# A change to a kernel

A Trainium2 kernel in Tile. Each change is traced through the code before it is run; then its result is given, and at the end why.

## The inputs

From the reference program:

~~~python
D_MODEL = 1024
BATCH = 1
SEQ = 512
DEPTH = 1
DEC_BATCH = 8
DEC_SEQ = 4
PAST_LEN = 4096
PAGE_SIZE = 128
BR_WIDTH = D_MODEL
N_BRANCH = 4
SSD_HEAD_DIM = 64
SSD_HEADS = BR_WIDTH // SSD_HEAD_DIM
SSD_GROUPS = 2
SSD_STATE = 128
SSD_CONV = 4
SSD_CONV_DIM = BR_WIDTH + 2 * SSD_GROUPS * SSD_STATE
S5_GROUP = 16
S5_GROUPS = BR_WIDTH // S5_GROUP
S5_STATE = 64
ML_HEADS = 4
ML_HEAD_DIM = BR_WIDTH // ML_HEADS
MEM_TOKENS = 256
XA_HEADS = 4
XA_HEAD_DIM = BR_WIDTH // XA_HEADS
CHUNK = 64
EPS = 1e-6
IN_SIZES = (BR_WIDTH, SSD_CONV_DIM, SSD_HEADS, BR_WIDTH, BR_WIDTH, BR_WIDTH, BR_WIDTH, BR_WIDTH,
            ML_HEADS, ML_HEADS, BR_WIDTH, BR_WIDTH, BR_WIDTH, BR_WIDTH, N_BRANCH * D_MODEL)
D_IN = sum(IN_SIZES)
kernel_name = 'hybrid_ssd_s5_mlstm_memxattn_step'
_first_inputs = setup_inputs
_narrow_inputs = setup_inputs
~~~

The reference program's inputs, by name, type and shape:

~~~text
x_prompt: float32 [1, 512, 1024]
x_sample: float32 [8, 4, 1024]
mem_prompt: float32 [1, 256, 1024]
cache_mem_k: float32 [1, 8, 256, 4, 256]
cache_mem_v: float32 [1, 8, 256, 4, 256]
state_ssd_conv: float32 [1, 8, 3, 1536]
state_ssd: float32 [1, 8, 16, 64, 128]
state_s5_re: float32 [1, 8, 64, 64]
state_s5_im: float32 [1, 8, 64, 64]
state_mlstm_c: float32 [1, 8, 4, 256, 256]
state_mlstm_n: float32 [1, 8, 4, 256]
state_mlstm_m: float32 [1, 8, 4]
norm_in: float32 [1, 1024]
w_in: float32 [1, 1024, 15896]
b_gate: float32 [1, 4096]
b_igate: float32 [1, 4]
b_fgate: float32 [1, 4]
ssd_conv_w: float32 [1, 4, 1536]
ssd_conv_b: float32 [1, 1536]
ssd_dt_bias: float32 [1, 16]
ssd_a_log: float32 [1, 16]
ssd_d: float32 [1, 16]
ssd_norm: float32 [1, 1024]
s5_a_re: float32 [1, 64, 64]
s5_a_im: float32 [1, 64, 64]
s5_log_dt: float32 [1, 64]
s5_b_re: float32 [1, 64, 64, 16]
s5_b_im: float32 [1, 64, 64, 16]
s5_c_re: float32 [1, 64, 16, 64]
s5_c_im: float32 [1, 64, 16, 64]
s5_d: float32 [1, 1024]
s5_glu_w: float32 [1, 1024, 1024]
s5_glu_b: float32 [1, 1024]
ml_norm: float32 [1, 4, 256]
mem_norm: float32 [1, 1024]
w_mem_kv: float32 [1, 1024, 2048]
w_down: float32 [1, 4, 1024, 1024]
w_out: float32 [1, 1024, 1024]
final_norm: float32 [1024]
~~~

## The kernel

This version passes the check below. Parts that the changes do not touch are left out, as marked.

~~~python
from contextlib import ExitStack
import concourse.bass as bass
import concourse.tile as tile
from concourse import mybir
from concourse.masks import make_identity
from concourse._compat import with_exitstack
F32 = mybir.dt.float32
F32R = mybir.dt.float32r
AF = mybir.ActivationFunctionType
ALU = mybir.AluOpType
AX = mybir.AxisListType
PSUM = bass.MemoryType.PSUM
MUL, ADD, SUB, MAX, MIN = ALU.mult, ALU.add, ALU.subtract, ALU.max, ALU.min
P = 128
D = 1024
TP = 512
NB = 8
TS = 32
NT = TP + TS
HALF = NT // 2
NK = D // P
EPS = 1e-6
NEG = -1.0e30
GSQ = (0.7978845608028654 * 0.044715) ** 0.5
C_Z_SSD, C_XBC, C_DT, C_U, C_Z_S5 = 0, 1024, 2560, 2576, 3600
C_Q, C_K, C_V, C_I, C_F, C_O, C_Z_ML = 4624, 5648, 6672, 7696, 7700, 7704, 8728
C_QX, C_ZX, C_G = 9752, 10776, 11800
@with_exitstack
def hybrid_kernel(ctx: ExitStack, tc: tile.TileContext, I, O):
    nc = tc.nc
    V, G, S, T = nc.vector, nc.gpsimd, nc.scalar, nc.tensor
    dma = nc.sync.dma_start
    cst = ctx.enter_context(tc.tile_pool(name="cst", bufs=1))
    wp = ctx.enter_context(tc.tile_pool(name="wp", bufs=2))
    psg = ctx.enter_context(tc.tile_pool(name="psg", bufs=2, space=PSUM))
    pst = ctx.enter_context(tc.tile_pool(name="pst", bufs=4, space=PSUM))
    def ctile(shape, name, dt=F32):
        return cst.tile(shape, dt, name=name, tag=name)
    def bank(name="bk"):
        return pst.tile([P, 512], F32, name=name, tag="bk")
    def bc(ap, axis, n):
        ap = ap.unsqueeze(axis)
        shape = list(ap.shape)
        shape[axis] = n
        return ap.to_broadcast(shape)
    def copy(eng, out, in_):
        if eng is S:
            S.copy(out, in_)
        else:
            eng.tensor_copy(out, in_)
    def tt(eng, out, a, b, op):
        eng.tensor_tensor(out, a, b, op)
    def stt(out, a, s, b, op0, op1):
        V.scalar_tensor_tensor(out, a, s, b, op0, op1)
    def cmul(e1, e2, outr, outi, ar, ai, br, bi, t1, t2):
        tt(e1, outr, ar, br, MUL)
        tt(e2, t1, ai, bi, MUL)
        tt(e1, outr, outr, t1, SUB)
        tt(e2, outi, ar, bi, MUL)
        tt(e1, t2, ai, br, MUL)
        tt(e2, outi, outi, t2, ADD)
    st0 = ctx.enter_context(ExitStack())
    x0 = st0.enter_context(tc.tile_pool(name="x0", bufs=2, side="right", reuse_waits="tile"))
    def load(w):
        raw = wp.tile([P, NK, P], F32, name="raw", tag="raw", bufs=3)
        dma(raw, w.rearrange("(k p) c -> p k c", p=P))
        return raw
    def wcols(c0):
        return I["w_in"][0][:, c0:c0 + P]
    xn, qraw = [], []
    QL = (2, 3, 4)
    nrow = x0.tile([P, D], F32, name="nrow", tag="nrow", bufs=1)
    for c in range(5):
        xt = x0.tile([P if c < 4 else TS, D], F32, name="xt", tag=f"xt{c}", bufs=1)
        dma(xt, I["x_prompt"][0, c * P:(c + 1) * P, :] if c < 4 else I["x_sample"].rearrange("b t d -> (b t) d"))
        xn.append(xt)
        if c == 0:
            dma(nrow, I["norm_in"].to_broadcast([P, D]))
        if c in QL:
            qraw.append(load(wcols(C_QX + len(qraw) * P)))
    ident = ctile([P, P], "ident")
    make_identity(nc, ident)
# ... lines 83 to 88 left out
    def exp_pow(out, x):
        p = x.shape[0]
        e = ecol[0:p, :]
        while len(e.shape) < len(x.shape):
            e = e.unsqueeze(1)
        tt(G, out, e.to_broadcast(list(x.shape)), x, ALU.pow)
    def rsqrt_col(out, ss, scale):
        p, n = ss.shape
        G.tensor_scalar(out, ss, scale, EPS, MUL, ADD)
        tt(G, out, out, nhalf[0:p, :].to_broadcast([p, n]), ALU.pow)
    mneg = ctile([P, P], "mneg")
# ... lines 100 to 126 left out
    kst = [cst.tile([P, 2, NT], F32R, name=f"kst{q}", tag=f"st{q}") for q in range(4)]
    merged = ctile([P, NK, NT], "merged")
    x2, o2 = (xh, xl), (oh, ol)
    ev = ctx.enter_context(tc.tile_pool(name="ev", bufs=2))
    def halves(t):
        return t.rearrange("p (a t) -> p a t", a=2)
    def unit(w, op, perm=False, raw=None, cols=HALF, nh=2, apart=False, later=False, cuts=None):
        if raw is None:
            raw = load(w)
        hi = wp.tile([P, NK, P], F32R, name="whi", tag="whi")
        lo = wp.tile([P, NK, P], F32R, name="wlo", tag="wlo")
        rv, hv, lv = raw, hi, lo
        if perm:
            rv = raw.rearrange("p k (g c) -> p k g c", c=16)
            hv = hi.rearrange("p k (c g) -> p k g c", g=8)
            lv = lo.rearrange("p k (c g) -> p k g c", g=8)
        S.copy(hv, rv)
        tt(V, lv, rv, hv.bitcast(F32), SUB)
        ps = psg.tile([P, 2, 512], F32, name="pu", tag="pu")
        xhi, xlo = op
        def part(rng):
            for k in range(NK):
                for wt, xt, first in ((hi, xhi, k == 0), (hi, xlo, False), (lo, xhi, False)):
                    last = k == NK - 1 and wt is lo
                    for a in rng:
                        c0, c1 = cuts[a] if cuts else (a * cols, (a + 1) * cols)
                        T.matmul(ps[:, a, 0:c1 - c0], wt[:, k, :], xt[:, k, c0:c1], start=first, stop=last)
        if later:
            return ps, part
        for rng in ([(a,) for a in range(nh)] if apart else (range(nh),)):
            part(rng)
        return ps
    def zgate(pool, c0, tag="zz", bufs=None):
        pu = unit(wcols(c0), x2)
        z = pool.tile([P, NT], F32, name="zz", tag=tag, bufs=bufs)
        S.activation(halves(z), pu[:, :, 0:HALF], AF.Tanh, scale=0.5)
        stt(halves(z), halves(z), 1.0, pu[:, :, 0:HALF], ADD, MUL)
        return z
    def put(hv, lv, v, scale):
        S.activation(hv, v, AF.Copy, scale=scale)
        stt(lv, v, scale, hv.bitcast(F32), MUL, SUB)
    def take(src, scale):
        for i in range(NK):
            put(oh[:, i, :], ol[:, i, :], src[i], scale)
    def gate_down(k, first=False, ahead=2, place=None):
        gq = []
        def gate(i):
            pg = unit(wcols(C_G + k * D + i * P), x2)
            g = place(i) if place else ev.tile([P, NT], F32, name="gt", tag="gt")
            S.activation(halves(g), pg[:, :, 0:HALF], AF.Tanh, scale=0.5, bias=colh("b_gate", k * NK + i))
            gq.append(g)
        for i in range(ahead):
            gate(i)
            yield
        for i in range(NK):
            g = gq[i]
            pd = unit(I["w_down"][0, k][:, i * P:(i + 1) * P], o2)
            if first:
                stt(halves(merged[:, i, :]), halves(g), 1.0, pd[:, :, 0:HALF], ADD, MUL)
            else:
                stt(halves(g), halves(g), 1.0, pd[:, :, 0:HALF], ADD, MUL)
                tt(G, merged[:, i, :], merged[:, i, :], g, ADD)
            yield i + 1
            if i + ahead < NK:
                gate(i + ahead)
                yield
    def step(gen, n=1):
        for _ in range(n):
            next(gen, None)
    early = []
    EC, NE, ECUT = 1, 2, ((0, 256), (256, NT))
    for c in range(5):
        n = P if c < 4 else TS
        sq = x0.tile([P, D], F32, name="sq", tag="sq")
        ss = x0.tile([P, 1], F32, name="ss", tag="ss")
        S.activation(sq[0:n], xn[c], AF.Square, accum_out=ss[0:n])
        r = x0.tile([P, 1], F32, name="r", tag="r")
        rsqrt_col(r[0:n], ss[0:n], 1.0 / D)
        stt(xn[c], xn[c], r[0:n], nrow[0:n], MUL, MUL)
        if c < 4:
# ... lines 207 to 214 left out
            if c == EC:
                for i in range(NE):
                    early.append(unit(None, x2, raw=qraw[i], later=True, cuts=ECUT))
                    early[i][1]((0,))
        else:
# ... lines 220 to 227 left out
    xp0 = xp0c.enter_context(tc.tile_pool(name="xp0", bufs=1, side="left", reuse_waits="tile"))
    rowA = xp0.tile([116, P], F32, name="rowA", tag="rowA")
    r0 = 0
    offs = {}
    for nm, n in (("b_gate", 32), ("mem_norm", 8), ("ssd_conv_w", 48), ("ssd_conv_b", 12),
                  ("ssd_norm", 8), ("s5_glu_b", 8)):
        src = I[nm][0]
# ... lines 235 to 247 left out
    rowB = xp0.tile([40, P], F32, name="rowB", tag="rowB")
# ... lines 249 to 257 left out
    def col(nm, i):
        o = offs[nm] + i
        return colA[:, o:o + 1]
    def colh(nm, i):
        o = offs[nm] + i
        return colH[:, o:o + 1]
    xp0c.close()
    xac = ExitStack()
    xa = xac.enter_context(tc.tile_pool(name="xa", bufs=1, side="right", reuse_waits="tile"))
    krow = [kst[i // 2][:, i % 2, 0:512].rearrange("p (r m) -> p r m", r=2) for i in range(NK)]
    vh, vl = (xa.tile([P, 2, D], F32R, name=n, tag=n) for n in ("vh", "vl"))
    qs = xa.tile([P, 8, TS], F32, name="qxs", tag="qxs")
    zs = xa.tile([P, 8, TS], F32, name="zxs", tag="zxs")
    for i in range(3):
# ... lines 272 to 278 left out
        else:
            pu = unit(wcols(C_QX + i * P), x2, raw=qraw[i])
            S.copy(halves(oh[:, i, :]), pu[:, :, 0:HALF])
            tt(V, halves(ol[:, i, :]), pu[:, :, 0:HALF], halves(oh[:, i, :].bitcast(F32)), SUB)
            V.tensor_copy(qs[:, i, :], pu[:, 1, 240:272])
    xmc = ExitStack()
    xm = xmc.enter_context(tc.tile_pool(name="xm", bufs=1, side="right", reuse_waits="tile"))
    mh = xm.tile([P, NK, 256], F32R, name="mh", tag="mh")
    mlo = xm.tile([P, NK, 256], F32R, name="mlo", tag="mlo")
    xm0c = ExitStack()
    xm0 = xm0c.enter_context(tc.tile_pool(name="xm0", bufs=1, side="right", reuse_waits="tile"))
    for c in range(2):
        xt = xm0.tile([P, D], F32, name="mt", tag="mt", bufs=2)
        dma(xt, I["mem_prompt"][0, c * P:(c + 1) * P, :])
        sc = xm0.tile([P, 2], F32, name="msc", tag="msc")
        sq = xm0.tile([P, D], F32, name="msq", tag="msq")
        S.activation(sq, xt, AF.Square, accum_out=sc[:, 0:1])
# ... lines 296 to 298 left out
        for hb in range(2):
# ... lines 300 to 304 left out
            f = xm0.tile([P, 4, P], F32, name="mf", tag="mf")
# ... lines 306 to 309 left out
    for i in range(3, NK):
        pu = unit(wcols(C_QX + i * P), x2)
        S.copy(halves(oh[:, i, :]), pu[:, :, 0:HALF])
        tt(V, halves(ol[:, i, :]), pu[:, :, 0:HALF], halves(oh[:, i, :].bitcast(F32)), SUB)
        V.tensor_copy(qs[:, i, :], pu[:, 1, 240:272])
    def mem_units():
        for i in range(16):
            pu = unit(I["w_mem_kv"][0][:, i * P:(i + 1) * P], (mh, mlo), cols=256, nh=1)
            src = xm.tile([P, 256], F32, name="vfm", tag="vfm", bufs=2)
            S.copy(src, pu[:, 0, 0:256])
# ... lines 320 to 326 left out
            mo = xm.tile([P, 2, P], F32, name="mo", tag="mo", bufs=2)
# ... lines 328 to 337 left out
    def mtemp(n):
        moff[0] += n
        assert moff[0] <= NK * NT
        return mflat[:, moff[0] - n:moff[0]]
    arow = mtemp(512)[0:32].rearrange("p (i n) -> p i n", i=4)
    bri = mtemp(1024).rearrange("p (r a c) -> p r a c", r=2, c=16)
# ... lines 344 to 351 left out
    for i, nm in enumerate(("re", "im")):
        s5_loads.append((arow[:, i, :], I["s5_a_" + nm][0].rearrange("(a b) n -> a (b n)", b=2)))
        s5_loads.append((bri[:, i], I["s5_b_" + nm][0].rearrange("(a b) n c -> (b n) a c", b=2)))
    for i, nm in enumerate(("re", "im")):
        for b in range(4):
            for g2 in range(2):
                s5_loads.append((crs[i][:, b, g2, :], I["s5_c_" + nm][0].rearrange("(b a h) c n -> b h a c n", b=4, h=2)[b, g2]))
        for q in range(2):
            s5_loads.append((hrs[:, i, q, :], I["state_s5_" + nm][0].rearrange("b (a h) n -> (b a) (h n)", h=2)[q * P:(q + 1) * P, :]))
    mu = mem_units()
    xk = xmc.enter_context(tc.tile_pool(name="xk", bufs=2, side="right", reuse_waits="tile"))
    pacc = pst.tile([P, 512], F32, name="pacc3", tag="bk")
    def scores(b, qm, kts):
        for dt in range(2):
            for h in range(4):
                T.matmul(pacc[32 * h:32 * h + 32, 0:256], qm[:, 2 * h + dt, :], kts[h][:, dt, :],
                         start=b == 0 and dt == 0, stop=b == 7 and dt == 1, tile_position=(0, 32 * h))
    held = None
    for b in range(NB):
        step(mu, 2)
        if held:
            scores(*held)
        qm = xk.tile([P, 8, TS], F32, name="qmx", tag="qmx")
        tt(G, qm, qs, bc(bmask[:, b, :], 1, 8), MUL)
        kb = xk.tile([P, 2, D], F32, name="kb", tag="kb")
# ... lines 377 to 380 left out
        for h in range(4):
            kt_ = xk.tile([P, 2, 256], F32, name="kbt", tag="kbt", bufs=6)
            kts.append(kt_)
            pb = bank("pkt")
            for dt in range(2):
# ... lines 386 to 392 left out
    xv = xac.enter_context(tc.tile_pool(name="xv", bufs=2, side="right", reuse_waits="tile"))
    xp = xac.enter_context(tc.tile_pool(name="xh", bufs=1, side="right", reuse_waits="tile"))
    sc = xv.tile([P, 2], F32, name="xss", tag="xss")
    V.tensor_reduce(sc[:, 0:1], pacc[:, 0:256], AX.X, MAX)
    V.tensor_scalar(sc[:, 0:1], sc[:, 0:1], -1.0 / 16.0, None, MUL)
    ps_ = xv.tile([P, 256], F32, name="pss", tag="pss", bufs=1)
    S.activation(ps_, pacc[:, 0:256], AF.Exp, scale=1.0 / 16.0, bias=sc[:, 0:1], accum_out=sc[:, 1:2])
    V.reciprocal(sc[:, 1:2], sc[:, 1:2])
    V.tensor_scalar(ps_, ps_, sc[:, 1:2], None, MUL)
# ... lines 402 to 404 left out
    pts = xv.tile([P, 2, P], F32, name="pts", tag="pts", bufs=1)
    V.tensor_copy(pts.rearrange("p m t -> p (m t)"), pb[:, 0:256])
    def heads_():
        for h in range(4):
            qrow = slice(2 * h, 2 * h + 2)
            qx = (oh[:, qrow], ol[:, qrow])
            pr_ = xp.tile([P, 4, 256], F32, name="prb", tag="prb", bufs=2)
            sc = xp.tile([P, 8], F32, name="xsc", tag="xsc", bufs=2)
            for hb in range(2):
# ... lines 414 to 422 left out
                for a in range(2):
                    c = 2 * hb + a
                    S.activation(pr_[:, c, :], pb[:, a * 256:(a + 1) * 256], AF.Exp, scale=1.0 / 16.0,
                                 bias=sc[:, c:c + 1], accum_out=sc[:, 4 + c:5 + c])
            V.reciprocal(sc[:, 4:8], sc[:, 4:8])
            for c in range(4):
                V.tensor_scalar(pr_[:, c, :], pr_[:, c, :], sc[:, 4 + c:5 + c], None, MUL)
            ph, pl = (xp.tile([P, 2, TP], F32R, name=n, tag=n) for n in ("ph", "pl"))
# ... lines 431 to 449 left out
    s5 = s5c.enter_context(tc.tile_pool(name="s5", bufs=1, side="left", reuse_waits="tile"))
    NV = 80
    def pt_(shape, name, dt=F32):
        return s5.tile(shape, dt, name=name, tag=name)
# ... lines 454 to 469 left out
    def s5_setup():
# ... lines 471 to 485 left out
        MAGIC = 12582912.0
# ... lines 487 to 573 left out
    pacc = pst.tile([P, 512], F32, name="pacc4", tag="bk")
    def s5_rot(q):
# ... lines 576 to 578 left out
        for m in range(6):
# ... lines 580 to 582 left out
            else:
                ts_ = [s5r.tile([P, 8 * n], F32, name="rt", tag=t) for t in ("sc1", "sc2")]
# ... lines 585 to 588 left out
    for b in range(NB):
        step(hd)
        step(su, 2)
        pm = xv.tile([P, 8, TS], F32, name="pmx", tag="qmx")
        tt(G, pm, pts.rearrange("p m (h t) -> p (m h) t", h=4), bc(bmask[:, b, :], 1, 8), MUL)
        vbs = []
        for m in range(2):
            vb = xv.tile([P, D], F32, name="vb", tag="vb")
            dma(vb, I["cache_mem_v"][0, b, m * P:(m + 1) * P].rearrange("p h d -> p (h d)"))
            vbs.append(vb)
        for m in range(2):
            for h in range(4):
                T.matmul(pacc[32 * h:32 * h + 32, 0:256], pm[:, 4 * m + h, :], vbs[m][:, h * 256:(h + 1) * 256],
                         start=b == 0 and m == 0, stop=b == 7 and m == 1, tile_position=(0, 32 * h))
    step(hd, 16)
    step(su, 4)
    stp = [cst.tile([P, 2, NT], F32, name=f"st{q}", tag=f"st{q}") for q in range(4)]
    stag = [stp[i // 2][:, i % 2] for i in range(NK)]
# ... lines 607 to 609 left out
    os2 = xv.tile([P, 256], F32, name="os2", tag="pss", bufs=1)
    V.tensor_copy(os2, pacc[:, 0:256])
    pb = bank("pxo")
    for dt in range(2):
        T.transpose(pb[:, dt * P:(dt + 1) * P], os2[:, dt * P:(dt + 1) * P], ident)
    yv = xv.tile([P, 8, TS], F32, name="yvx", tag="yvx", bufs=1)
    for dt in range(2):
        tt(V, yv.rearrange("p (h a) t -> p a h t", a=2)[:, dt], pb[:, dt * P:(dt + 1) * P].rearrange("p (h t) -> p h t", h=4),
           zs.rearrange("p (h a) t -> p a h t", a=2)[:, dt], MUL)
    put(oh[:, :, TP:NT], ol[:, :, TP:NT], yv, 0.5)
    xac.close()
    gd = gate_down(3, first=True)
    s5d = s5c.enter_context(tc.tile_pool(name="s5d", bufs=2, space=bass.MemoryType.DRAM))
    s5r = s5c.enter_context(tc.tile_pool(name="s5r", bufs=1, side="right", reuse_waits="tile"))
    kds = [s5d.tile([32, 4, 2, 240], F32, name=f"kd{i}", tag=f"kd{i}", bufs=1) for i in range(2)]
    kz = s5r.tile([P, 2, P], F32, name="kz", tag="kt")
    G.memset(kz, 0.0)
    for kd in kds:
        for a in range(4):
            dma(kd[:, a, :, 0:112], kz[32 * a:32 * a + 32, :, 0:112])
    def s5_in(f):
        pu = unit(wcols(C_U + f * P), x2, perm=True)
        uf = s5r.tile([P, 8, NV], F32, name="uf", tag="uf", bufs=1)
        G.memset(uf[:, 4:8, 0:8], 0.0)
        G.memset(uf[:, 0:4, 72:80], 0.0)
        S.copy(uf[:, :, 8:42], pu[:, 0, 0:272].rearrange("p (k s) -> p s k", s=8))
        S.copy(uf[:, :, 42:72], pu[:, 1, 0:240].rearrange("p (k s) -> p s k", s=8))
        us = pu[:, 1, 240:272].rearrange("p (b t) -> p t b", t=4)
        S.copy(uf[:, 0:4, 0:8], us)
        S.copy(uf[:, 4:8, 72:80], us)
        U = s5r.tile([P, 8, NV], F32, name="U", tag="U", bufs=3)
        ud = s5d.tile([8, P, NV], F32, name="ud", tag="ud")
        dma(ud.rearrange("q p k -> p q k")[:, ::-1], uf)
        dma(U, ud.rearrange("q (c g) k -> (q c) g k", g=8))
        return U
    def s5_mats(f):
        gs = slice(4 * f, 4 * f + 4)
        def e4(a, m):
            return bc(a[:, 0:m, gs].rearrange("p l a -> p a l"), 3, 16)
        bm = s5r.tile([P, 2, 4, 8, 16], F32, name="bm", tag="bm")
        q1 = s5r.tile([P, 4, 9, 16], F32, name="q1", tag="sc1")
        q2 = s5r.tile([P, 4, 9, 16], F32, name="q2", tag="sc2")
        bbrf, bbif = bc(bbr[:, gs, :], 2, 8), bc(bbi[:, gs, :], 2, 8)
        cmul(V, G, bm[:, 0], bm[:, 1], e4(pwr, 8), e4(pwi, 8), bbrf, bbif, q1[:, :, 0:8, :], q2[:, :, 0:8, :])
        cm = s5r.tile([P, 8, 9, 16], F32, name="cm", tag="cm", bufs=2)
        cmv = cm.rearrange("p (a b) l c -> p a b l c", b=2)
        ctrf, ctif = bc(ctr[:, gs, :], 2, 9), bc(cti[:, gs, :], 2, 9)
        q1 = s5r.tile([P, 4, 9, 16], F32, name="q1", tag="sc1")
        q2 = s5r.tile([P, 4, 9, 16], F32, name="q2", tag="sc2")
# ... lines 659 to 663 left out
        q1 = s5r.tile([P, 4, 9, 16], F32, name="q1", tag="sc1")
        q2 = s5r.tile([P, 4, 9, 16], F32, name="q2", tag="sc2")
# ... lines 666 to 670 left out
        bbs = s5r.tile([P, 4, 2, 16], F32, name="bbs", tag="bbs", bufs=2)
        for ri, src in enumerate((bbr, bbi)):
            for g2 in range(2):
                dma(bbs[64 * ri:64 * ri + 64, :, g2, :], src[64 * g2:64 * g2 + 64, gs])
        return bm, cm, bbs
    def s5_mats2(f, bm, cm, bbs):
        bt = s5r.tile([P, 2, 4, P], F32, name="bt", tag="bt")
        for ri in range(2):
            pb = bank("pbt")
            for a in range(4):
                T.transpose(pb[:, a * P:(a + 1) * P], bm[:, ri, a].rearrange("p l c -> p (l c)"), ident)
            S.copy(bt[:, ri].rearrange("p a n -> p (a n)"), pb)
        pk = bank("pk")
        for g2 in range(2):
            for a in range(4):
                T.matmul(pk[32 * a:32 * a + 32, g2 * P:(g2 + 1) * P], bbs[:, a].rearrange("p g c -> p (g c)"),
                         cm[:, 2 * a + g2, 0:8, :].rearrange("p l c -> p (l c)"), start=True, stop=True,
                         tile_position=(0, 32 * a))
        kt = s5r.tile([P, 2, P], F32, name="kt", tag="kt")
        S.copy(kt.rearrange("p g x -> p (g x)"), pk[:, 0:256])
        stt(kt[:, :, 0:16], bc(i16, 1, 2), dcol[:, f:f + 1], kt[:, :, 0:16], MUL, ADD)
        kd = kds[f % 2]
        for a in range(4):
            dma(kd[:, a, :, 112:240], kt[32 * a:32 * a + 32])
        tp = [s5r.tile([P, 4, P], F32, name="tp", tag=f"tp{g2}", bufs=2) for g2 in range(2)]
        for g2 in range(2):
            dma(tp[g2], bass.AP(tensor=kd.tensor, offset=kd.offset + g2 * (16 * 1920 + 240),
                                         ap=[[16, 8], [1920, 16], [480, 4], [1, P]]))
        return bt, cm, tp, ev_[f // 2][:, :, f % 2]
    def s5_scan(f, U, bt, E):
        gs = slice(4 * f, 4 * f + 4)
# ... lines 702 to 709 left out
        gr = s5r.tile([P, 4, 64], F32, name="gr", tag="gr")
        gi = s5r.tile([P, 4, 64], F32, name="gi", tag="gi")
        t1 = s5r.tile([P, 4, 64], F32, name="t1", tag="t1")
        t2 = s5r.tile([P, 4, 64], F32, name="t2", tag="t2")
# ... lines 714 to 723 left out
        hs_ = s5r.tile([P, 8, 73], F32, name="hs", tag="hs")
        hsv = hs_.rearrange("p (a b) k -> p a b k", b=2)
        G.memset(hs_[:, :, 8:9], 0.0)
        t1 = s5r.tile([P, 4, 64], F32, name="t1", tag="t1")
        t2 = s5r.tile([P, 4, 64], F32, name="t2", tag="t2")
        t3 = s5r.tile([P, 4, 64], F32, name="t3", tag="t3")
        t4 = s5r.tile([P, 4, 64], F32, name="t4", tag="t4")
# ... lines 731 to 744 left out
        t1 = s5r.tile([P, NB, 4], F32, name="s1", tag="t1")
        t2 = s5r.tile([P, NB, 4], F32, name="s2", tag="t2")
# ... lines 747 to 749 left out
        tt(V, hni, hni, vv[1][:, :, 64:72].rearrange("p a b -> p b a"), ADD)
        return hs_
    def s5_y(f, U, cm, tp, hs_):
        yj = s5r.tile([P, 8, 72], F32, name="yj", tag="uf")
        for hb in range(2):
            py = bank("py")
            for g4 in range(4):
                g = 4 * hb + g4
                for first, rows in ((True, U), (False, hs_)):
                    for q in range(2):
                        w = tp[g % 2][:, g // 2, 64 * q:64 * q + 64] if first else cm[:, g, 1 + 4 * q:5 + 4 * q, :].rearrange("p l c -> p (l c)")
                        T.matmul(py[64 * q:64 * q + 64, g4 * 72:(g4 + 1) * 72], w, rows[:, g, 0:72], start=first, stop=not first)
            S.copy(yj[:, 4 * hb:4 * hb + 4, :].rearrange("p g k -> p (g k)"), py[:, 0:288])
        yt = s5r.tile([P, 8, 72], F32, name="yt", tag="yt")
        yd = s5d.tile([P, 8, 72], F32, name="yd", tag="yd")
        dma(yd, yj)
        for j in range(8):
            dma(yt[:, j, :], bass.AP(tensor=yd.tensor, offset=yd.offset + j * 16 * 576, ap=[[72, 8], [576, 16], [1, 72]]))
        return yt
    def s5_out(f, yt):
        ga = stag[f]
        parts = ((yt[:, :, 8:72], ga[:, 0:TP].rearrange("p (j k) -> p j k", j=8), ga[:, 0:TP].rearrange("p (k j) -> p j k", j=8)),
                 (yt[:, 0:4, 0:8], ga[:, TP:NT].rearrange("p (t b) -> p t b", t=4), ga[:, TP:NT].rearrange("p (b t) -> p t b", t=4)))
        for y, t, _ in parts:
            S.activation(t, y, AF.Square, scale=GSQ)
            stt(t, t, 0.7978845608028654, y, ADD, MUL)
        S.activation(ga, ga, AF.Tanh)
        for y, t, _ in parts:
            stt(y, t, 1.0, y, ADD, MUL)
        for y, _, o in parts:
            S.copy(o, y)
    us_, yt = [s5_in(0)], None
    mt_ = s5_mats2(0, *s5_mats(0))
    step(gd)
    us_.append(s5_in(1))
    step(gd)
    for f in range(8):
        bt, cm, tp, E = mt_
        hs_ = s5_scan(f, us_[f], bt, E)
        if f < 7:
            ma = s5_mats(f + 1)
        if f > 0:
            s5_out(f - 1, yt)
        step(gd)
        if f < 6:
            us_.append(s5_in(f + 2))
        if f < 7:
            mt_ = s5_mats2(f + 1, *ma)
        step(gd, (0, 1, 1, 1, 1, 0, 1, 1)[f])
        yt = s5_y(f, us_[f], cm, tp, hs_)
        if f % 2 == 0 and f // 2 + 1 in range(1, 4):
            s5_rot(f // 2 + 1)
    s5_out(7, yt)
    ph = bank("pho")
    T.transpose(ph[0:64, 0:P], hp, ident)
    ho = [s5r.tile([P, 4, P], F32, name="ho", tag=t) for t in ("sc1", "sc2")]
    S.copy(ho[0][0:64, 2, :], ph[0:64, 0:P])
    for ri in range(2):
        dma(O[6 + ri][0, 0], ho[0][0:64, 2, 64 * ri:64 * ri + 64])
        pq = bank("phq")
# ... lines 810 to 813 left out
    s5c.close()
    step(gd, 16)
    mid = ctx.enter_context(tc.tile_pool(name="mid", bufs=1, side="right", reuse_waits="tile"))
    def mtile(shape, name, dt=F32):
        return mid.tile(shape, dt, name=name, tag=name)
    AM = mtile([112, NT], "AM", F32R)
# ... lines 820 to 823 left out
    def glu(gl):
        zq = []
        for i in range(2):
            zq.append(zgate(gl, C_Z_S5 + i * P, bufs=2))
            yield
        for i in range(NK):
            pg = unit(I["s5_glu_w"][0][:, i * P:(i + 1) * P], o2)
            sg = gl.tile([P, NT], F32, name="sg", tag="sg")
            S.activation(halves(sg), pg[:, :, 0:HALF], AF.Tanh, scale=0.5, bias=colh("s5_glu_b", i))
            stt(sg, sg, 1.0, zq[i], ADD, MUL)
            tt(G, stag[i], stag[i], sg, MUL)
            yield
            if i < NK - 2:
                zq.append(zgate(gl, C_Z_S5 + (i + 2) * P, bufs=2))
                yield
    with tc.tile_pool(name="sd", bufs=1, side="right", reuse_waits="tile") as sd:
        def dtile(shape, name, dt=F32):
            return sd.tile(shape, dt, name=name, tag=name)
        def head_pair(pool, j):
            hp2 = pool.tile([112, 2, 64], F32R, name="hp2", tag="hp2")
            V.tensor_copy(hp2, bc(eB[:, 2 * j:2 * j + 2], 2, 64))
            return hp2.rearrange("p h q -> p (h q)")
        glp = tc.tile_pool(name="glp", bufs=1, side="left", reuse_waits="tile")
        gl = glp.__enter__()
        gg = glu(gl)
        step(gg, 2)
        raw = wp.tile([P, NK, P], F32, name="raw", tag="raw", bufs=3)
        G.memset(raw, 0.0)
        for d0, c0, n in ((0, C_DT, 16), (32, C_I, 4), (64, C_F, 4)):
            dma(raw[:, :, d0:d0 + n], I["w_in"][0][:, c0:c0 + n].rearrange("(k p) c -> p k c", p=P))
        pu = unit(None, x2, raw=raw)
        bcol = dtile([96, 4], "bcol")
        G.memset(bcol, 0.0)
# ... lines 857 to 863 left out
        BC = dtile([P, 4, NT], "BC")
# ... lines 865 to 869 left out
        AH = dtile([112, NT], "AH", F32R)
        dec = dtile([P, 128], "dec")
        sdpc = ExitStack()
        sdp = sdpc.enter_context(tc.tile_pool(name="sdp", bufs=1, side="right", reuse_waits="tile"))
        TM = sdp.tile([P, 4, P], F32, name="TM", tag="TM")
        btok = sdp.tile([P, 4, 2, P], F32, name="btok", tag="btok")
        cbT = sdp.tile([P, 2, TP], F32, name="cbT", tag="cbT")
        decP = dec[:, 0:64].rearrange("p (c h) -> p c h", c=4)
        decS = dec[:, 64:128].rearrange("p (j b) -> p j b", j=8)
        def rows():
            with tc.tile_pool(name="sx", bufs=1, side="left", reuse_waits="tile") as sx:
                smask = sx.tile([16, NT], F32, name="smask", tag="smask")
# ... lines 882 to 884 left out
                X = sx.tile([96, NT], F32, name="spX", tag="spX")
                e = sx.tile([96, NT], F32, name="spe", tag="spe")
                z = sx.tile([96, NT], F32, name="spz", tag="spz")
                q = sx.tile([96, NT], F32, name="spq", tag="spq")
                sp = sx.tile([96, NT], F32, name="sp", tag="sp")
                V.tensor_scalar(halves(X), pu[0:96, :, 0:HALF], bcol[:, 0:1], bcol[:, 1:2], ADD, MUL)
                irow = sx.tile([4, NT], F32, name="irow", tag="irow")
                S.activation(halves(irow), pu[32:36, :, 0:HALF], AF.Identity, bias=bcol[32:36, 0:1])
                yield
                stt(e, X, -1.0, X, MUL, MIN)
# ... lines 895 to 908 left out
                lfrow = sx.tile([4, NT], F32, name="lfrow", tag="lfrow")
                V.tensor_scalar(lfrow, sp[64:68, :], -1.0, None, MUL)
                RS = sx.tile([P, NT], F32, name="RS", tag="RS")
# ... lines 912 to 916 left out
                la = sx.tile([16, NT], F32, name="la", tag="spX")
                V.tensor_scalar(la, sp[0:16], nega, -1.0, MUL, MUL)
                acs = sx.tile([16, NT], F32, name="acs", tag="acs")
# ... lines 920 to 923 left out
                tl = sx.tile([16, NT], F32, name="tl", tag="spe")
# ... lines 925 to 931 left out
                eacs = sx.tile([16, NT], F32, name="eacs", tag="spz")
                S.activation(eacs, acs, AF.Exp)
                for o, src in ((0, acs), (64, eacs)):
                    S.copy(AH[o:o + 16], src)
                    hs = sx.tile([16, NT], F32, name="hs", tag="spq")
# ... lines 937 to 939 left out
                dd = sx.tile([16, 4, 16], F32, name="dd", tag="dd")
# ... lines 941 to 955 left out
                d0 = sx.tile([4, NT], F32, name="d0", tag="spX")
                d1 = sx.tile([4, NT], F32, name="d1", tag="spe")
                V.tensor_copy(d0, lfrow)
                V.tensor_copy(d1, irow)
                m0 = sx.tile([4, 12], F32, name="m0", tag="m0")
                mt = sx.tile([4, NB], F32, name="mt", tag="mt")
# ... lines 962 to 966 left out
                mrow = sx.tile([4, NT], F32, name="mrow", tag="spz")
                V.tensor_tensor_scan(mrow, d0, d1, 0.0, ADD, MAX)
                yield
                brw = sx.tile([4, NT], F32, name="brw", tag="spq")
# ... lines 971 to 974 left out
                MR = sx.tile([P, NT], F32, name="MR", tag="RS")
                G.memset(MR, 0.0)
                yield
                bs = sx.tile([4, NT], F32, name="bs", tag="sp")
                tt(V, bs, irow, brw, SUB)
                V.tensor_copy(MR[0:4], bs)
                am = sx.tile([4, NT], F32, name="am", tag="spX")
                tt(V, am, brw, mrow, SUB)
                S.activation(MR[96:100], mrow, AF.Exp, scale=-1.0)
                yield
                wi_ = sx.tile([4, NT], F32, name="wi_", tag="irow")
                we = sx.tile([4, NT], F32, name="we", tag="lfrow")
# ... lines 987 to 1000 left out
                dm = sx.tile([4, 12, 4], F32, name="dm", tag="dd")
# ... lines 1002 to 1020 left out
        for _ in range(9):
            step(rw, 2)
            step(gg)
        srp = tc.tile_pool(name="sdr", bufs=2, side="right", reuse_waits="tile")
        sr = srp.__enter__()
        for q in range(3):
            cvr = sr.tile([24, 512], F32, name="cvr", tag="M", bufs=1)
# ... lines 1028 to 1032 left out
        CW = 572
        def conv(ct):
            pu = unit(wcols(C_XBC + ct * P), x2)
            R = sr.tile([P, CW], F32, name="cR", tag="cR")
            G.memset(R[:, 0:3], 0.0)
            S.copy(halves(R[:, 3:3 + NT]), pu[:, :, 0:HALF])
            sv = R[:, 515:571].rearrange("p (b s) -> p b s", s=7)
            V.tensor_copy(sv[:, :, 3:7], pu[:, 1, 240:272].rearrange("p (b t) -> p b t", t=4))
            V.tensor_copy(sv[:, :, 0:3], cvs[:, ct, :].rearrange("p (b t) -> p b t", t=3))
            V.tensor_copy(cgat[:, ct, 0:3], R[:, 512:515])
            V.tensor_copy(cgat[:, ct, 3:27].rearrange("p (b t) -> p b t", t=3), sv[:, :, 4:7])
            y = sr.tile([P, CW], F32, name="cY", tag="cY", bufs=1)
            w = 568
            yw = y[:, 0:w]
            V.tensor_scalar(yw, R[:, 0:w], colh("ssd_conv_w", ct), colh("ssd_conv_b", ct), MUL, ADD)
            for j in range(1, 4):
                stt(yw, R[:, j:j + w], colh("ssd_conv_w", 12 * j + ct), yw, MUL, ADD)
            S.activation(R[:, 0:w], yw, AF.Tanh)
            return R, y
        def samp(t):
            return t[:, 515:571].rearrange("p (b s) -> p b s", s=7)[:, :, 0:4]
        for i in range(4):
            step(gg, 2)
            R, y = conv(8 + i)
            stt(BC[:, i, 0:TP], R[:, 0:TP], 1.0, y[:, 0:TP], ADD, MUL)
            stt(BC[:, i, TP:NT].rearrange("p (b t) -> p b t", t=4), samp(R), 1.0, samp(y), ADD, MUL)
        for g in range(2):
            pb = bank("pbt")
            for c in range(4):
                T.transpose(pb[:, c * P:(c + 1) * P], BC[:, g, c * P:(c + 1) * P], ident)
            S.copy(btok[:, :, g, :], pb.rearrange("p (c n) -> p c n", c=4))
            pb = bank("pcb")
            for c in range(4):
                sl = slice(c * P, (c + 1) * P)
                T.matmul(pb[:, sl], BC[:, g, sl], BC[:, 2 + g, sl], start=True, stop=True)
            V.tensor_copy(cbT[:, g, :], pb)
        step(gg, 16)
        glp.__exit__(None, None, None)
        take(stag, 0.125)
        gd = gate_down(1)
        for j in range(8):
            g = j // 4
            R, y = conv(j)
            x = sr.tile([P, TP], F32, name="xj", tag="xj", bufs=1)
            stt(x, R[:, 0:TP], 1.0, y[:, 0:TP], ADD, MUL)
            stt(xs[:, j, :].rearrange("p (b t) -> p b t", t=4), samp(R), 1.0, samp(y), ADD, MUL)
            zz = zgate(sr, C_Z_SSD + j * P)
            V.tensor_copy(zs[:, j, :], zz[:, TP:NT])
            pb = bank("pxt")
            for c in range(4):
                T.transpose(pb[:, c * P:(c + 1) * P], x[:, c * P:(c + 1) * P], ident)
            xd = sr.tile([P, 4, 2, 64], F32, name="xd", tag="xd", bufs=1)
            xe = sr.tile([P, 4, 2, 64], F32, name="xe", tag="xe", bufs=1)
# ... lines 1086 to 1088 left out
            M = sr.tile([P, 2, TP], F32, name="M", tag="M", bufs=1)
# ... lines 1090 to 1103 left out
            Y = sr.tile([P, TP], F32, name="Y", tag="Y", bufs=1)
# ... lines 1105 to 1108 left out
            SS = sr.tile([P, 4, P], F32, name="SS", tag="SS", bufs=1)
# ... lines 1110 to 1116 left out
            fo = sr.tile([P, P], F32, name="fo", tag="fo")
# ... lines 1118 to 1125 left out
            ea = sr.tile([P, 3 * P], F32, name="ea", tag="ea", bufs=1)
# ... lines 1127 to 1132 left out
            else:
                S.activation(Y, stag[j][:, 0:TP], AF.Square)
                tt(G, sqa[:, 0:TP], sqa[:, 0:TP], Y, ADD)
            step(gd)
        for q in range(3):
            pb = bank("pco")
            for a in range(4):
                T.transpose(pb[0:27, a * P:(a + 1) * P], cgat[:, q * 4 + a, :], ident)
            cvo = sr.tile([27, 512], F32, name="cvo", tag="M", bufs=1)
# ... lines 1142 to 1146 left out
        srp = tc.tile_pool(name="sds", bufs=2, side="right", reuse_waits="tile")
        sr = srp.__enter__()
        mqp = tc.tile_pool(name="mlq", bufs=1, side="left", reuse_waits="tile")
        mq = mqp.__enter__()
        qs, ks, vs = (mq.tile([P, 8, TS], F32, name=n, tag=n) for n in ("qs", "ks", "vs"))
        def ml_qkv(h, dst):
            for t, keep, c0, sc in zip(dst, (qs, ks, vs), (C_Q, C_K, C_V), (1.0, 1.0 / 16.0, 1.0)):
                for dt in range(2):
                    pu = unit(wcols(c0 + h * 256 + dt * P), x2)
                    S.mul(halves(t[:, dt]), pu[:, :, 0:HALF], sc)
                    if dt == 0:
                        yield
                V.tensor_copy(keep[:, 2 * h:2 * h + 2, :], t[:, :, TP:NT])
                yield
        bstk = sr.tile([96, 2, P], F32R, name="bstk", tag="bstk", bufs=1)
        cbs = sr.tile([TS, 2, TS], F32, name="cbs", tag="cbs", bufs=1)
        for g in range(2):
# ... lines 1164 to 1166 left out
            bf = sr.tile([TS, P], F32, name="bf", tag="bf", bufs=1)
# ... lines 1168 to 1172 left out
        Ms = sr.tile([TS, 16, TS], F32, name="Ms", tag="Ms", bufs=1)
# ... lines 1174 to 1181 left out
        xds = sr.tile([TS, 16, 64], F32, name="xds", tag="xds", bufs=1)
        xeh = sr.tile([96, 8, P], F32R, name="xeh", tag="xeh", bufs=1)
        for hb in range(2):
# ... lines 1185 to 1189 left out
            xef = sr.tile([TS, 8, 64], F32, name="xef", tag="rsc", bufs=1)
# ... lines 1191 to 1196 left out
        pacc = pst.tile([P, 512], F32, name="pacc", tag="bk")
        qkv = [mq.tile([P, 2, NT], F32, name=n, tag=n) for n in ("qh", "kh", "vh")]
        qg = ml_qkv(0, qkv)
        def old_states(b, cmk, sT):
            for qd in range(4):
                T.matmul(pacc[32 * qd:32 * qd + 32, 0:256], cmk[:, qd // 2, :],
                         sT[:, 2 * qd:2 * qd + 2, :].rearrange("p a n -> p (a n)"), start=b == 0, stop=b == 7,
                         tile_position=(0, 32 * qd))
        held = None
        for b in range(NB):
            step(gd)
            if b > 1:
                step(qg)
            if held:
                old_states(*held)
            bm = sr.tile([96, 2, P], F32R, name="bmk", tag="bmk")
            V.tensor_scalar(bm, bstk.bitcast(F32), brow[:, b:b + 1], None, MUL)
            cmk = sr.tile([P, 2, TS], F32, name="cmk", tag="cmk")
            tt(V, cmk, BC[:, 2:4, TP:NT], bc(bmask[:, b, :], 1, 2), MUL)
            sos = []
            sT = sr.tile([P, 8, P], F32, name="sT", tag="sT", bufs=1)
            for hb in range(2):
                so = sr.tile([P, 4, P], F32, name="so", tag="so", bufs=3)
                dma(so, I["state_ssd"][0, b, 8 * hb:8 * hb + 8].rearrange("(j h) q n -> (h q) j n", h=2))
                sos.append(so)
                pb = bank("pso")
                for a in range(4):
# ... lines 1224 to 1235 left out
        py = bank("pys")
        for qd in range(4):
            yis = sr.tile([TS, 4, 64], F32, name="yis", tag="bmk")
            tt(V, yis, pacc[32 * qd:32 * qd + 32, 0:256].rearrange("p (h q) -> p h q", h=4),
               bc(TMs[:, 96 + 4 * qd:100 + 4 * qd], 2, 64), MUL)
            for j in (2 * qd, 2 * qd + 1):
                o = py[:, j * TS:(j + 1) * TS]
                a = 2 * (j % 2)
                T.matmul(o, yis[:, a:a + 2, :].rearrange("p h q -> p (h q)"), ident[0:TS, 0:TS], start=True, stop=False)
                for h2 in range(2):
                    T.matmul(o[64 * h2:64 * h2 + 64], xds[:, 2 * j + h2, :], Ms[:, 2 * j + h2, :], start=False, stop=True)
        ys = sr.tile([P, 8, TS], F32, name="ys", tag="ys", bufs=1)
        tt(V, ys, xs, bc(colB[:, 32:40], 2, TS), MUL)
# ... lines 1249 to 1253 left out
        V.tensor_reduce(sqa[:, TP:NT], ys.rearrange("p j t -> p t j"), AX.X, ADD)
        step(gd, 17)
        step(qg, 6)
        gd = gate_down(0)
        step(gd, 2)
        pb = bank("pss")
        for c in range(5):
            n = P if c < 4 else TS
            T.matmul(pb[0:n, c:c + 1], sqa[:, c * P:c * P + n], ones[:, 0:1], start=True, stop=True)
        rc = sr.tile([P, 5], F32, name="rc", tag="rc", bufs=1)
# ... lines 1264 to 1270 left out
        rsc = sr.tile([P, NT], F32, name="rsc", tag="rsc", bufs=1)
# ... lines 1272 to 1279 left out
    mlp = tc.tile_pool(name="mls", bufs=1, side="right", reuse_waits="tile")
    ml = mlp.__enter__()
    os_, zs2 = (ml.tile([P, 8, TS], F32, name=n, tag=n) for n in ("os", "zs2"))
    nfin = ml.tile([P, 8], F32, name="nfin", tag="nfin")
    CE = 258
    with tc.tile_pool(name="mlr", bufs=1, side="right", reuse_waits="tile") as mr:
        for h in range(4):
            qh, kh, vh = qkv
            if h < 3:
                qkv = [(mq if h % 2 else mr).tile([P, 2, NT], F32, name=n, tag=n) for n in ("qh", "kh", "vh")]
# ... lines 1290 to 1294 left out
            W = mr.tile([P, TP], F32, name="W", tag="W")
# ... lines 1296 to 1305 left out
            Wh, Wl = (mr.tile([P, TP], F32R, name=n, tag=n) for n in ("Wh", "Wl"))
            S.copy(Wh, W)
            tt(V, Wl, W, Wh.bitcast(F32), SUB)
            num = mr.tile([P, 4, CE], F32, name="num", tag="num")
            cc = None
            for c in range(4):
# ... lines 1312 to 1316 left out
                kth, ktl = (mr.tile([P, 256], F32R, name=n, tag=n, bufs=2) for n in ("kth", "ktl"))
                vth, vtl = (mr.tile([P, CE], F32R, name=n, tag=n, bufs=2) for n in ("vth", "vtl"))
# ... lines 1319 to 1333 left out
                cn = mr.tile([P, 2, CE], F32, name="cc", tag="cc", bufs=2)
# ... lines 1335 to 1344 left out
            V.tensor_copy(nfin[:, 2 * h:2 * h + 2], cc[:, :, 256])
            step(qg, 6)
            den = mr.tile([P, 4], F32, name="den", tag="den")
            stt(den, num[:, :, 256], -1.0, num[:, :, 256], MUL, MAX)
# ... lines 1349 to 1352 left out
            to = mr.tile([P, 2, NT], F32, name="to", tag="to")
            sq = mr.tile([P, TP], F32, name="sqm", tag="sqm")
            for dt in range(2):
                pu = unit(wcols(C_O + h * 256 + dt * P), x2)
                S.activation(halves(to[:, dt]), pu[:, :, 0:HALF], AF.Tanh, scale=0.5)
                V.tensor_copy(os_[:, 2 * h + dt, :], to[:, dt, TP:NT])
                pb = bank("pht")
# ... lines 1360 to 1365 left out
                else:
                    s2 = mr.tile([P, TP], F32, name="sq2", tag="W")
# ... lines 1368 to 1372 left out
            rc = mr.tile([P, 4], F32, name="rcm", tag="rcm")
# ... lines 1374 to 1384 left out
    with tc.tile_pool(name="mss", bufs=1, side="right", reuse_waits="tile") as ms:
        def stile(shape, name, dt=F32):
            return ms.tile(shape, dt, name=name, tag=name)
# ... lines 1388 to 1390 left out
        kf = ms.tile([TS, 4, 256], F32, name="kf", tag="km")
# ... lines 1392 to 1433 left out
        pacc = pst.tile([P, 512], F32, name="pacc2", tag="bk")
        for b in range(NB):
            qm = ms.tile([P, 8, TS], F32, name="qm", tag="qm", bufs=2)
            tt(G, qm, qs, bc(bmask[:, b, :], 1, 8), MUL)
            km = ms.tile([96, D], F32R, name="km", tag="km")
            V.tensor_scalar(km, k3.bitcast(F32), brow[:, b:b + 1], None, MUL)
            cbs_ = []
            for hb in range(2):
                cb = ms.tile([P, 4, CE], F32, name="cb", tag="cb", bufs=5)
                dma(cb[:, :, 0:256], I["state_mlstm_c"][0, b, 2 * hb:2 * hb + 2].rearrange("h (a p) e -> p (h a) e", p=P))
                V.tensor_copy(cb[:, :, 256], nold[:, b, 4 * hb:4 * hb + 4])
                cbs_.append(cb)
            for dt in range(2):
                for h in range(4):
# ... lines 1448 to 1479 left out
        S.activation(hv, hf, AF.Square, accum_out=sc[:, 1:2])
# ... lines 1481 to 1486 left out
        for h in range(4):
            tt(V, stp[h][:, :, TP:NT], ph[:, 0:256].rearrange("p (d h t) -> p h d t", d=2, h=4)[:, h], zs2[:, 2 * h:2 * h + 2], MUL)
        step(gd, 17)
        gsl = [mq.tile([P, 2, NT], F32, name="g" + n, tag=n) for n in ("qh", "kh", "vh")]
        gd = gate_down(2, ahead=8, place=lambda i: ev.tile([P, NT], F32, name="gt", tag="gt") if i < 2 else gsl[i // 2 - 1][:, i % 2])
        step(gd, 8)
    mlp.__exit__(None, None, None)
    take(stag, 0.25)
    fop = tc.tile_pool(name="fml", bufs=1, side="right", reuse_waits="tile")
    mlo = fop.__enter__().tile([P, NK, NT], F32R, name="mlo", tag="mlo")
    mhi = [cst.tile([P, 2, NT], F32R, name=f"mh{q}", tag=f"st{q}") for q in range(4)]
    for i in gd:
        if i:
            put(mhi[(i - 1) // 2][:, (i - 1) % 2], mlo[:, i - 1], merged[:, i - 1, :], 0.5)
    mqp.__exit__(None, None, None)
    with tc.tile_pool(name="fo", bufs=1, side="right", reuse_waits="tile") as fo:
        slots = []
        for n in ("xh", "xl", "oh", "ol"):
            t = cst.tile([P, 4, NK, P], F32R, name="w" + n, tag=n)
            slots += [t[:, q] for q in range(4)]
        fg = fo.tile([P, D], F32, name="fg", tag="fg")
        dma(fg, I["final_norm"].rearrange("(o d) -> o d", o=1).to_broadcast([P, D]))
        xrb, xr4, xra = (fo.tile([P, n, D], F32, name=f"xr{n}", tag=t) for n, t in ((2, "xrb"), (1, "xr4"), (2, "xra")))
        xfb, xf4 = (fo.tile([P, n, D], F32, name=f"xf{n}", tag=t) for n, t in ((2, "xfb"), (1, "xf4")))
        def rows_of(io, c):
            return io[0][0, c * P:(c + 1) * P, :] if c < 4 else io[1].rearrange("b t d -> (b t) d")
        for t, c0, n in ((xrb, 2, 2), (xr4, 4, 1), (xra, 0, 2)):
            for c in range(n):
                dma(t[:, c] if c0 < 4 else t[0:TS, c], rows_of((I["x_prompt"], I["x_sample"]), c0 + c))
        ss = fo.tile([P, 5, NK], F32, name="fss", tag="fss")
        G.memset(ss, 1.0)
        sc = fo.tile([P, 5], F32, name="fsc", tag="fsc")
        def product(t0, t1, i):
# ... lines 1520 to 1525 left out
            pu = psg.tile([P, 2, 512], F32, name="pu", tag="pu")[:, 0, 0:w]
# ... lines 1527 to 1530 left out
            o = fo.tile([P, 288], F32, name="of", tag="of", bufs=2)
            copy(V, o[:, 0:P], pu[:, 0:P])
            copy(V, o[:, P:w], pu[:, P:w])
            return o
        def finish(t0, groups, i, o):
            end = t0 == 0 and i == NK - 1
            cols = slice(i * P, (i + 1) * P)
            for c0, c1, xr, xf in groups:
# ... lines 1539 to 1544 left out
                for c in range(c0, c1):
                    sq = fo.tile([P, P], F32, name="fsq", tag="fsq", bufs=4)
                    S.activation(sq[0:n], xr[0:n, c - c0, cols], AF.Square, accum_out=ss[0:n, c, i:i + 1])
                tt(V if end else G, xf[0:n, :, cols], v, bc(fg[0:n, cols], 1, c1 - c0), MUL)
        def norm_out(groups):
# ... lines 1550 to 1552 left out
            for h in (slice(0, 512), slice(512, D)):
                for g0, g1, _, xf in groups:
                    n = P if g1 < 5 else TS
                    for c in range(g0, g1):
                        v = xf[0:n, c - g0, h]
                        if c % 2:
                            S.activation(v, v, AF.Copy, scale=sc[0:n, c:c + 1])
                        else:
                            V.tensor_scalar(v, v, sc[0:n, c:c + 1], None, MUL)
# ... lines 1562 to 1564 left out
        for i in range(2 * NK):
# ... lines 1566 to 1569 left out
            if i == NK:
                norm_out(groups)
                groups = ((0, 2, xra, fo.tile([P, 2, D], F32, name="xf0", tag="xrb")),)
# ... lines 1573 to 1576 left out
_INS = ['x_prompt', 'x_sample', 'mem_prompt', 'cache_mem_k', 'cache_mem_v', 'state_ssd_conv', 'state_ssd',
        'state_s5_re', 'state_s5_im', 'state_mlstm_c', 'state_mlstm_n', 'state_mlstm_m', 'norm_in', 'w_in',
        'b_gate', 'b_igate', 'b_fgate', 'ssd_conv_w', 'ssd_conv_b', 'ssd_dt_bias', 'ssd_a_log', 'ssd_d',
        'ssd_norm', 's5_a_re', 's5_a_im', 's5_log_dt', 's5_b_re', 's5_b_im', 's5_c_re', 's5_c_im', 's5_d',
        's5_glu_w', 's5_glu_b', 'ml_norm', 'mem_norm', 'w_mem_kv', 'w_down', 'w_out', 'final_norm']
_OUTS = [((1, 512, 1024), 'float32'), ((8, 4, 1024), 'float32'), ((1, 1, 256, 4, 256), 'float32'),
# ... lines 1583 to 1587 left out
def kernel(**inputs):
# ... lines 1589 to 1592 left out
    from concourse.bass_utils import run_bass_kernel_spmd as _run
    nc = _bacc.Bacc("TRN2", target_bir_lowering=False, num_devices=1)
    arrays, ins, outs = {}, {}, []
    for name in _INS:
        a = _np.ascontiguousarray(inputs[name])
        arrays[f"in_{name}_dram"] = a
        ins[name] = nc.dram_tensor(f"in_{name}_dram", a.shape, _mybir.dt.from_np(a.dtype), kind="ExternalInput").ap()
    for i, (shape, dtype) in enumerate(_OUTS):
        dt = _mybir.dt.from_np(_np.dtype(dtype))
        outs.append(nc.dram_tensor(f"out_{i}_dram", shape, dt, kind="ExternalOutput").ap())
    with _tile.TileContext(nc, schedule_with_timeline_sim=True) as tc:
        hybrid_kernel(tc, ins, outs)
    r = _run(nc, [arrays], core_ids=[0])
    return tuple(r.results[0][f"out_{i}_dram"] for i in range(len(_OUTS)))
~~~

## The check

Each version is built for the chip and then run in the instruction-level simulator with its race detector on. The run must end, and the outputs must be finite and agree with the reference within bounds. A version can fail by a data race, a semaphore race, a deadlock, NaN or inf, wrong values, a read of memory that it has not written, or a refusal by the build. The simulator fills memory that was never written with NaN and refuses most reads of bytes that still belong to an earlier tile. Tile gives a tile its slot at its first write; tiles of one tag take their slots in the order in which the code first writes them, while other ready work may be reordered; a deadlock over slots is found when the kernel is built. The race detector takes semaphore waits and drains, with what follows from them, as order. Queue order serves between TensorE's matmuls and transposes, except in the row-tile case below; on another engine it does not order a compute instruction's write after an earlier compute instruction's read, whatever the distance. It also counts as data races, when nothing orders them, two engines on one PSUM bank and 32-partition quadrant, reads included; two matmuls from different row tiles of one tiling mode into one bank and quadrant; and two Pool instructions in which different Q7 cores both read or both write the same 16 partitions, the cores being counted from each operand's start partition. A wait on an engine's compute instruction covers its earlier compute instructions. Most reads of SBUF or PSUM bytes last written under another tensor's name are refused, padding included.

## Change 1, to the kernel above

~~~diff
--- before.py
+++ after.py
@@ -168,9 +168,14 @@
     def take(src, scale):
         for i in range(NK):
             put(oh[:, i, :], ol[:, i, :], src[i], scale)
-    def gate_down(k, first=False, ahead=2, place=None):
+    def gate_down(k, first=False, ahead=2, place=None, kept=None):
         gq = []
         def gate(i):
+            if kept is not None:
+                g = ev.tile([P, NT], F32, name="gt", tag="gt")
+                dma(g, kept[i])
+                gq.append(g)
+                return
             pg = unit(wcols(C_G + k * D + i * P), x2)
             g = place(i) if place else ev.tile([P, NT], F32, name="gt", tag="gt")
             S.activation(halves(g), pg[:, :, 0:HALF], AF.Tanh, scale=0.5, bias=colh("b_gate", k * NK + i))
@@ -190,6 +195,13 @@
             if i + ahead < NK:
                 gate(i + ahead)
                 yield
+    def gate_keep(k, kept):
+        for i in range(NK):
+            pg = unit(wcols(C_G + k * D + i * P), x2)
+            g = ev.tile([P, NT], F32, name="gt", tag="gt")
+            S.activation(halves(g), pg[:, :, 0:HALF], AF.Tanh, scale=0.5, bias=colh("b_gate", k * NK + i))
+            dma(kept[i], g)
+            yield
     def step(gen, n=1):
         for _ in range(n):
             next(gen, None)
@@ -618,7 +630,10 @@
            zs.rearrange("p (h a) t -> p a h t", a=2)[:, dt], MUL)
     put(oh[:, :, TP:NT], ol[:, :, TP:NT], yv, 0.5)
     xac.close()
-    gd = gate_down(3, first=True)
+    gd = gate_down(3, first=True, ahead=1)
+    gdr = ctx.enter_context(tc.tile_pool(name="gdr", bufs=1, space=bass.MemoryType.DRAM))
+    kept = [gdr.tile([P, NT], F32, name=f"gk{i}", tag=f"gk{i}") for i in range(NK)]
+    gk = gate_keep(1, kept)
     s5d = s5c.enter_context(tc.tile_pool(name="s5d", bufs=2, space=bass.MemoryType.DRAM))
     s5r = s5c.enter_context(tc.tile_pool(name="s5r", bufs=1, side="right", reuse_waits="tile"))
     kds = [s5d.tile([32, 4, 2, 240], F32, name=f"kd{i}", tag=f"kd{i}", bufs=1) for i in range(2)]
@@ -1069,7 +1084,7 @@
         step(gg, 16)
         glp.__exit__(None, None, None)
         take(stag, 0.125)
-        gd = gate_down(1)
+        gd = gate_down(1, kept=kept)
         for j in range(8):
             g = j // 4
             R, y = conv(j)
~~~

### Trace

1. The hunks, in order.
 a. `gate_down` gets a parameter `kept=None`. With it set, `gate(i)` takes an `ev` tile of tag `gt` ([128, 544] F32, 2 slots), issues `dma(g, kept[i])`, appends and returns, with no `unit` and no Tanh.
 b. A new generator `gate_keep(k, kept)`: per i a `unit` (PSUM tag `pu`, SBUF tags `raw`, `whi`, `wlo`), a Tanh into a `gt` tile, then `dma(kept[i], g)` and a yield.
 c. `gate_down(3, first=True)` becomes `ahead=1`. A DRAM pool `gdr` is opened on `ctx`, eight DRAM tiles `gk0`..`gk7` of [128, 544] F32 are named, and `gk = gate_keep(1, kept)` is made.
 d. `gate_down(1)` becomes `gate_down(1, kept=kept)`.

2. Hunk c, the changed `ahead`. With `ahead=2` the generator yields 2 times in the prologue, 8 times after the downs and 6 times after later gates: 16. With `ahead=1` it yields 1, 8 and 7 times: also 16.
 Trips: trip 0 is gate(0) then a yield; next comes the down of i = 0 into `merged[:, 0, :]`, then gate(1); in the middle, the down of i = 4 and then gate(5); at the end, the down of i = 7, where 7 + 1 < 8 is false, so no gate follows.
 Does `gq[i]` exist at each down? gate(i + 1) runs after down i, so `gq` holds i + 1 entries when down i begins, and index i is present.
 The drain after `s5c.close()` is `step(gd, 16)`, and `next(gen, None)` tolerates exhaustion, so all eight downs are emitted whatever earlier steps consumed.

3. Does the second step now reach a down too early? Before, the two `step(gd)` calls ahead of the f loop were gates 0 and 1; now the second is the down of i = 0, which reads `o2` = (oh, ol).
 The last printed writer before it is `put(oh[:, :, TP:NT], ol[:, :, TP:NT], yv, 0.5)`, issued before `gd` is made. The prompt columns belong to `heads_`, partly left out, whose generator is drained by `step(hd, 16)` earlier in the code; its exact yield count is not visible, but the old order's third step came with no further `step(hd)` between. The read follows the same writes, and Tile derives the dependency from the accesses.

4. Slots of `gt` in that phase. At `ahead=1` one tile is live from gate to down, against two slots. Tile i = 2 reuses the slot of i = 0 after the down's write `merged[:, 0, :]`, already emitted. No cycle comes from this.

5. Hunk c, the DRAM pool. `gdr` goes on `ctx` and `s5d` on `s5c` after it; `s5c.close()` ends `s5d` while `gdr` stays, which is last in, first out in DRAM space. Each `gk{i}` has its own tag and `bufs=1`: 128 × 544 × 4 = 278,528 bytes, eight of them about 2.1 MiB of DRAM. SBUF does not grow: `gt` keeps its shape and 2 slots.

6. Hunk a, legality of the load. `dma` is `nc.sync.dma_start`; destination SBUF [128, 544] F32, source DRAM [128, 544] F32, equal dtype and shape, so no cast is asked of the SP queue. The innermost run is 2176 bytes per partition, 128 rows, so the Trainium skill's limit of 65,535 descriptors per engine is far away. The operand forms are sound.

7. Who writes `kept[i]` before that load? The only line writing any of the eight tiles is `dma(kept[i], g)` in `gate_keep`.
 `gate_keep` contains `yield`, so `gk = gate_keep(1, kept)` only makes a generator object; its body starts at the first `next`. The helper doing that is `step`, which calls `next(gen, None)`, or a `for` over the generator.

8. Where is `gk` advanced? The diff adds no `step(gk`, and no printed line names `gk` elsewhere. The s5 section steps `gd`, `hd` and `su`; then come `step(gd, 16)`, `step(gg, ...)` and `step(rw, 2)`.
 Could a left-out line do it? Those lines are ones the change does not touch, and `gk` and `gate_keep` are names born in this diff, so an untouched line cannot advance this object.
 Could a hunk be missing? Hunk starts: 168→168 with +5, 190→195 with +7, 618→630 with +3, 1069→1084. The offsets are 0, 5, 12 and 15, matching the added lines exactly, so nothing was inserted between the creation of `gk` and the use of `kept`.

9. The reader by hand. `gd = gate_down(1, kept=kept)` comes after `take(stag, 0.125)`. In the `for j in range(8)` loop the first `step(gd)` runs gate(0): it takes a `gt` tile and issues `dma(g, kept[0])`. The second reads `kept[1]`. The third runs the down of i = 0: `stt(halves(g), halves(g), 1.0, pd[:, :, 0:HALF], ADD, MUL)`, then the Pool add into `merged[:, 0, :]`. Later trips, the last in `step(gd, 17)`, read up to `kept[7]`.
 Each of the eight tiles is read with no write issued under its name. That write never occurs; the bytes are never-written memory. If the read were carried through, NaN would enter `merged` and the output, but the read comes before that.

10. The other places. `ev` slots with `kept`: gates 0 and 1 fill both slots and gate 2 follows down 0, whose add releases slot 0, so no stall. The later `gate_down(0)` and `gate_down(2, ahead=8, ...)` leave `kept` as None and take the old path. Branch 3's `first=True` writes initialise all eight `merged` rows before branch 1 adds to them.

11. Weighing. The unwritten DRAM read is certain on every schedule and arises at the first `step(gd)` of the SSD loop. NaN in outputs would be its consequence, so it ranks second. A refusal while building, since the tiles never get a slot, is possible in form but names the same fault. No race or slot cycle was found. The forecast is a failure by reading memory that was never written.

Verdict before the run: it reads memory that it has not written, or goes out of bounds (chance of passing: 2 in 100).

### Result

The version produced NaN or inf.

~~~text
NonfiniteError: gk0_2944 has 69632 nan elements, 100%
~~~

## Trying a fix

Steps 7 to 9 found this: `gate_keep` is never advanced, so `kept[0]`, the tile `gk0` of the message, is read unwritten; 128 × 544 is the message's 69632, hence 100%. A repair must advance `gk` eight times before branch 1, during s5, where `ahead=1` leaves a slot.

~~~diff
--- before.py
+++ after.py
@@ -807,4 +807,5 @@
             s5_out(f - 1, yt)
         step(gd)
+        step(gk)
         if f < 6:
             us_.append(s5_in(f + 2))
~~~

Eight trips of the f loop emit all eight stores before `gate_down(1, kept=kept)` loads them, and Tile orders each load after its store. New risk lies in the shared slots: at most one branch 3 `gt` tile is live when `gk` takes one, against two slots, and each `pu` is read at once. No SBUF or PSUM tag grows. A hidden slot cycle with left-out s5 lines is the remaining doubt. Chance of passing: 88 in 100.

The patched version passed the check.

The run confirms that the stores emitted in the s5 loop reach the loads, and that two `gt` slots are enough; the patched version was not run on a chip. The patch cures the fault and gives up no part of the change; beyond store before load it brings waits on the queues and slots that `gate_keep` shares with the s5 section. "A repair must advance `gk` eight times before branch 1" is too strict: each store has only to precede its own load.

## Why change 1 failed

The deciding rule is Python's: calling a generator function runs none of its body, and only `next` does. Before the change, `gate(i)` computed each gate itself and handed it to the down through `gq`, so nothing could be read unmade. A chip would be harmed too (not run): whatever lay in that DRAM would serve as the Tanh gate in branch 1's sum into `merged`.

The trace in hindsight. Steps 7 to 9 decided it. The hunk offsets 0, 5, 12 and 15 recount correctly, as do both totals of 16 yields and 278,528 bytes.

Step 9 is false in "the last in `step(gd, 17)`, read up to `kept[7]`": by the printed calls gate(7) is the 14th `next`, reached after eight in the j loop at b = 5 of the `NB` loop.

Step 11 is wrong to draw a refusal from "the tiles never get a slot": the message counts the elements of `gk0`, so it had memory, and the build raised no refusal. Step 11 and the verdict named the right fault, but the run reported it as NaN, the outcome that step 11 ranked second, and on `gk0` itself rather than on an output.

Step 3's order against `heads_` rested partly on left-out lines; the patched version, which keeps `ahead=1`, also supports it.

To carry over. When a change moves work into a Python generator and has later code read its results, find the line that advances that generator, and count that enough `next` calls come before each read.
